# A change to a kernel

A Trainium2 kernel in Tile for eight cores. Each change is traced through the code before it is run; then its result is given, and at the end why.

## The inputs

From the reference program:

~~~python
D_MODEL = 1024
BATCH = 1
SEQ = 1024
DEPTH = 2
N_MIXERS = 2
FOX_HEADS = 16
FOX_HEAD_DIM = D_MODEL // FOX_HEADS
Q_BLOCK = 128
SSM_D_INNER = 2 * D_MODEL
SSM_HEAD_DIM = 64
SSM_HEADS = SSM_D_INNER // SSM_HEAD_DIM
SSM_GROUPS = 8
SSM_HEADS_PER_GROUP = SSM_HEADS // SSM_GROUPS
SSM_STATE = 128
SSM_CONV = 4
SSM_CHUNK = 128
SSM_CONV_DIM = SSM_D_INNER + 2 * SSM_GROUPS * SSM_STATE
SSM_IN_DIM = SSM_D_INNER + SSM_CONV_DIM + SSM_HEADS
D_FF = 4 * D_MODEL
LN_EPS = 1e-5
RMS_EPS = 1e-5
kernel_name = 'hybrid_fox_ssd_sqrelu_deepnorm_adaln'
_drawn_inputs = setup_float32
def setup_float32(seed: int = 0) -> dict:
    key = jax.random.key(0)
    ks = jax.random.split(key, 24)
    n_a = (DEPTH + 1) // 2
    n_b = DEPTH // 2
    beta = (8.0 * DEPTH) ** -0.25
    f32 = jnp.float32
    def nrm(k, shape, fan_in, s=1.0):
        return jax.random.normal(k, shape, f32) * (s * fan_in ** -0.5)
    def small(k, shape, s=0.02):
        return jax.random.normal(k, shape, f32) * s
    dt0 = jnp.exp(jax.random.uniform(ks[17], (n_b, SSM_HEADS), f32, np.log(1e-3), np.log(1e-1)))
    dt_bias = dt0 + jnp.log(-jnp.expm1(-dt0))
    a_log = jnp.log(jax.random.uniform(ks[18], (n_b, SSM_HEADS), f32, 1.0, 16.0))
    return {
        'x': jax.random.normal(ks[0], (BATCH, SEQ, D_MODEL), f32),
        'c': jax.random.normal(ks[1], (BATCH, D_MODEL), f32),
        'ada_w': nrm(ks[2], (DEPTH, D_MODEL, 6 * D_MODEL), D_MODEL, 0.1),
        'ada_b': small(ks[3], (DEPTH, 6 * D_MODEL), 0.01),
        'ln_mix_g': 1.0 + small(ks[4], (DEPTH, D_MODEL)),
        'ln_mix_b': small(ks[5], (DEPTH, D_MODEL)),
        'ln_mlp_g': 1.0 + small(ks[6], (DEPTH, D_MODEL)),
        'ln_mlp_b': small(ks[7], (DEPTH, D_MODEL)),
        'mlp_w1': nrm(ks[8], (DEPTH, D_MODEL, D_FF), D_MODEL),
        'mlp_w2': nrm(ks[9], (DEPTH, D_FF, D_MODEL), D_FF, beta),
        'fox_w_in': nrm(ks[10], (n_a, D_MODEL, 3 * D_MODEL + FOX_HEADS), D_MODEL),
        'fox_b_f': 2.0 + small(ks[11], (n_a, FOX_HEADS), 0.1),
        'fox_w_o': nrm(ks[12], (n_a, D_MODEL, D_MODEL), D_MODEL, beta),
        'ssm_w_in': nrm(ks[13], (n_b, D_MODEL, SSM_IN_DIM), D_MODEL),
        'ssm_conv_w': nrm(ks[14], (n_b, SSM_CONV, SSM_CONV_DIM), SSM_CONV),
        'ssm_conv_b': small(ks[15], (n_b, SSM_CONV_DIM)),
        'ssm_dt_bias': dt_bias,
        'ssm_a_log': a_log,
        'ssm_d': 1.0 + small(ks[16], (n_b, SSM_HEADS)),
        'ssm_norm_w': 1.0 + small(ks[19], (n_b, SSM_D_INNER)),
        'ssm_w_out': nrm(ks[20], (n_b, SSM_D_INNER, D_MODEL), SSM_D_INNER, beta),
    }
def setup_float32(seed=0):
    import zlib
    import numpy as np
    out = dict(_drawn_inputs(seed))
    spreads = {}
    factors = {'ada_b': 3.74, 'fox_b_f': 5.192, 'ssm_conv_b': 5.975, 'ssm_d': 8.0, 'ssm_norm_w': 8.0}
    for name, (base, spread) in spreads.items():
        noise = np.random.default_rng([zlib.crc32(name.encode()), seed]).standard_normal(out[name].shape)
        drawn = base * np.exp(spread * noise) if base else spread * noise
        out[name] = __import__('jax').numpy.asarray(drawn.astype(out[name].dtype))
    for name, factor in factors.items():
        out[name] = (out[name] * factor).astype(out[name].dtype)
    return out
def setup_inputs():
    return {k: jnp.asarray(v).astype(jnp.bfloat16) for k, v in setup_float32(0).items()}
~~~

## The kernel

This version passes the check below. Parts that the changes do not touch are left out, as marked.

~~~python
from concourse import mybir
import concourse.bass as bass
F32 = mybir.dt.float32
BF = mybir.dt.bfloat16
A = mybir.AluOpType
ACT = mybir.ActivationFunctionType
X = mybir.AxisListType.X
NEG = -1.0e30
ALPHA = float(4.0 ** 0.25)
# ... lines 10 to 15 stand in the diff
    nc = tc.nc
    G = [list(range(8))]
    nosync = mybir.DependencyInfo(mybir.DependencyClass.NoSync, mybir.DependencyReason.SCHED_ONLY)
    dep = mybir.DependencyInfo(mybir.DependencyClass.Sync, mybir.DependencyReason.DATA)
    pid_sp = nc.sync.partition_id()
    pid_v = nc.vector.partition_id()
    def bc(ap, shape):
        return ap.to_broadcast(shape)
    specs = []
    def colspecs(src, ncols, width=256):
# ... lines 26 to 30 left out
    idx = {}
    def mark(name):
        idx[name] = len(specs)
# ... lines 34 to 37 left out
    order = [8, 9, 10, 11, 0, 1, 2, 3, 4, 5, 6, 7, 12, 13, 14, 15]
# ... lines 39 to 42 left out
    mark("wz2"); colspecs(wsrc[:, 1024:2048], 1024)
    mark("wout")
    for kc in range(2):
        colspecs(ins["ssm_w_out"][0][kc * 1024:(kc + 1) * 1024, :], 1024)
    mark("w1_1"); colspecs(ins["mlp_w1"][1], 4096)
# ... lines 48 to 53 stand in the diff
        lnp = es.enter_context(tc.sbuf_pool(name="lnp", bufs=1))
        hpool = es.enter_context(tc.sbuf_pool(name="hp", bufs=1))
        pp = es.enter_context(tc.psum_pool(name="ps", bufs=4))
        pp2 = es.enter_context(tc.psum_pool(name="ps2", bufs=2))
        def psA(dt=F32):
            return pp.tile([128, 512 if dt == F32 else 1024], dt, name="psA", tag="psA")
        def psB():
            return pp2.tile([128, 1024], F32, name="psB", tag="psB")
        wt = []
        winst = []
        def wchunk(i):
            while len(wt) < min(len(specs), i + LOOK):
                src, kk, wd = specs[len(wt)]
                t = wpool.tile([128, kk, wd], BF, name="w", tag="w")
                ins_ = nc.sync.dma_start(out=t[:], in_=src)
                if len(winst) >= DEPTH:
                    tc.add_manual_dep(ins_.ins, winst[-DEPTH].ins.name, dep, reason="pace")
                winst.append(ins_)
                wt.append(t)
            return wt[i]
        l0 = ExitStack()
        p0 = l0.enter_context(tc.sbuf_pool(name="l0", bufs=1))
        def load(out, in_, big=False):
            i_ = nc.sync.dma_start(out=out, in_=in_)
            if big:
                if len(winst) >= 2:
                    tc.add_manual_dep(i_.ins, winst[-2].ins.name, dep, reason="pace")
                winst.append(i_)
# ... lines 82 to 85 left out
        rowB = cst.tile([96, 128], BF, name="rowB")
# ... lines 87 to 93 left out
        wqk = wpool.tile([128, 8, 2, 128], BF, name="w", tag="w")
# ... lines 95 to 109 left out
        for i in range(5):
            t = wpool.tile([128, 8, 256], BF, name="w", tag="w")
            l, base = (0, pid_sp * 512 + 2048 + i * 256) if i < 2 else (1, pid_sp * 768 + (i - 2) * 256)
            load(t[:], ins["ada_w"][l].rearrange("(k p) n -> p k n", p=128)[:, :, bass.ds(base, 256)], True)
            aw2.append(t)
        rowC = cst.tile([128, 128], BF, name="rowC")
        load(rowC[:], ins["ssm_conv_w"][0].rearrange("t (k p) -> (t k) p", p=128))
        normb = cst.tile([128, 2048], BF, name="normb")
# ... lines 118 to 123 stand in the diff
        load(alogb[:], ins["ssm_a_log"][:, :].to_broadcast([128, 32]))
        dskb = cst.tile([128, 32], BF, name="dskb")
# ... lines 126 to 131 stand in the diff
        triu = cst.tile([128, 128], F32, name="triu")
        nc.vector.memset(triu[:], 1.0)
        nc.gpsimd.affine_select(out=triu[:], in_=triu[:], compare_op=A.is_ge, fill=0.0, base=0, pattern=[[1, 128]], channel_multiplier=-1)
# ... lines 135 to 140 left out
        strict = cst.tile([128, 128], BF, name="strict")
# ... lines 142 to 145 left out
        onesb = cst.tile([128, 128], BF, name="onesb")
# ... lines 147 to 149 left out
        dum = cst.tile([128, 1], F32, name="dum")
# ... lines 151 to 154 left out
        triub = cst.tile([128, 128], BF, name="triub")
# ... lines 156 to 160 left out
        nc.vector.memset(epst[:], EPS)
        cT = psA(BF)
# ... lines 163 to 188 stand in the diff
            for k in range(8):
# ... lines 190 to 206 stand in the diff
        vbps = psA()
        for k in range(8):
            nc.tensor.matmul(vbps[:, 0:130], bc(shb[:, k:k + 1], [128, 128]), wv[:, k, :], start=(k == 0), stop=(k == 7))
# ... lines 210 to 222 left out
        def vproj(r0, n):
            ps = psA()
            for r in range(n):
                for k in range(8):
                    nc.tensor.matmul(ps[:, r * 130:(r + 1) * 130], xT[:, k, (r0 + r) * 128:(r0 + r + 1) * 128], wvs[:, k, :], start=(r == 0 and k == 0), stop=(r == n - 1 and k == 7))
            pv = ps[:, 0:n * 130].rearrange("p (r c) -> p r c", c=130)
            nc.vector.tensor_tensor(out=ff[:, :, r0:r0 + n].rearrange("p h r -> p r h"), in0=pv[:, :, 128:130], in1=bc(vb[:, 128:130].unsqueeze(1), [128, n, 2]), op=A.add)
# ... lines 230 to 245 stand in the diff
                nc.tensor.matmul(bps[:, j:j + 1], wqk[:, k, j, :], shb[:, k:k + 1], start=(k == 0), stop=(k == 7))
        bqk = p0.tile([128, 2], F32, name="bqk")
# ... lines 248 to 257 stand in the diff
            for k in range(8):
                nc.tensor.matmul(ps[:], wqks[:, k, j, :], xT[:, k, sl], start=(k == 0), stop=(k == 7))
            for h in range(2):
                hs = slice(h * 64, (h + 1) * 64)
                if j == 0:
                    nc.vector.tensor_scalar(out=qa[0:64, h, sl], in0=ps[hs, :], scalar1=bqk[hs, 0:1], scalar2=0.125, op0=A.add, op1=A.mult)
                else:
# ... lines 265 to 271 stand in the diff
        cps = psA()
        nc.tensor.matmul(cps[:, 0:16], trim1[:], lf[:], start=True, stop=False)
# ... lines 274 to 325 left out
        def pav(Q):
# ... lines 327 to 338 left out
            tp = psA(BF)
# ... lines 340 to 343 left out
        def modpart(j0, n, c0, name):
# ... lines 345 to 348 left out
            m2 = cst.tile([128, n], F32, name="m2" + name)
            nc.vector.tensor_copy(m2[:], ps[:, 0:n])
            m2g = cst.tile([128, 8, n], F32, name="m2g" + name)
            with tc.collective(replica_groups=G, shared_outs=[m2g[:]], sems=1) as cc:
                cc.remote_dma_broadcast_einops(m2g[:], m2[:], remote_sem=cc.sems[0], repeat="R p f -> S p R f")
# ... lines 354 to 356 left out
        lnc = {}
# ... lines 358 to 379 left out
        def seq(text):
            for w in text.split():
                if w[0] == "a":
                    p1t(int(w[1]), int(w[2]))
                elif w[0] == "b":
                    p2t(int(w[1]), int(w[2]))
                elif w[0] == "m":
                    maxrow(int(w[1]))
                else:
                    pav(int(w[1]))
        qkproj(1, 0)
        seq("a20 a21 a30 a31")
        qkproj(1, 1)
        lT = psA(BF)
# ... lines 394 to 403 stand in the diff
        def proj_res(name, kk, rhs_of, g, xr):
            rs = lnp.tile([128, 8, 2, 128], BF, name="rs", tag="rs")
            st = psB()
            per = kk // 8
            for cg in range(4):
                ps = psA()
                for bb in range(2):
# ... lines 411 to 416 left out
                    nc.vector.scalar_tensor_tensor(out=rs[:, b, 0, :], in0=ps[:, bb * 128:(bb + 1) * 128], scalar=g[:, b:b + 1], in1=xr[:, b, :], op0=A.mult, op1=A.add)
                    nc.scalar.activation(rs[:, b, 1, :], rs[:, b, 0, :], ACT.Square)
                    if b == 3:
# ... lines 420 to 426 stand in the diff
            nc.vector.tensor_copy(mean[:, 0, :], st[:, 0:128])
            nc.vector.tensor_tensor(out=msq[:], in0=mean[:, 0, :], in1=mean[:, 0, :], op=A.mult)
# ... lines 429 to 447 stand in the diff
                nc.gpsimd.tensor_scalar(out=xr[:, b, :], in0=xh[:, b, :], scalar1=c[2][:, b:b + 1], scalar2=c[3][:, b:b + 1], op0=A.mult, op1=A.add)
            return xr
        def mlp(l, uT):
# ... lines 451 to 457 stand in the diff
            ws = [wchunk(w1 + i) for i in range(6)]
            for k in range(8):
                for f in range(12):
                    nc.tensor.matmul(pss[f // 4][:, (f % 4) * 128:(f % 4 + 1) * 128], ws[f // 2][:, k, (f % 2) * 128:(f % 2 + 1) * 128], uT[:, k, :],
# ... lines 462 to 464 left out
            for f4 in range(3, 8):
                ps = psA()
                for f in range(4):
                    w = wchunk(w1 + f4 * 2 + f // 2)
                    for k in range(8):
                        nc.tensor.matmul(ps[:, f * 128:(f + 1) * 128], w[:, k, (f % 2) * 128:(f % 2 + 1) * 128], uT[:, k, :], start=(k == 0), stop=(k == 7))
                act(f4, ps)
            return hT
        rs, st = proj_res("wo", 8, lambda k: recvo[:, k, :], gate[0, 0], xres)
# ... lines 474 to 516 stand in the diff
        dA = p1.tile([128, 32], F32, name="dA")
        nc.vector.scalar_tensor_tensor(out=dA[:], in0=dt[:, :, 0], scalar=-1.0, in1=aex[:], op0=A.mult, op1=A.mult)
# ... lines 519 to 565 stand in the diff
            for i, b in enumerate(blocks):
# ... lines 567 to 580 stand in the diff
                g = c * 2 + gg
# ... lines 582 to 599 stand in the diff
            for i in range(4):
                nc.tensor.transpose(tp[:, i * 128:(i + 1) * 128], cv[:, i, :], ident[:])
# ... lines 602 to 647 stand in the diff
            cc.wait_inc(cc.sems[0], 16, acquire=[recvS[:]])
        sendP = p1.tile([128, 8, 256], BF, name="sendP", tag="tc")
        recvP = p1.tile([128, 8, 256], BF, name="recvP")
        nc.gpsimd.memset(sendP[:, 0, :], 0.0)
        Hs = {}
        nc.gpsimd.tensor_copy(sendP[:, 1, :], recvS[:, 0, 0:256])
        for c in range(2, 8):
            Hs[c] = p1.tile([128, 256], F32, name="H", tag="H", bufs=4)
            for h in range(4):
                hd = slice(h * 64, h * 64 + 64)
                prev = recvS[:, 0, hd] if c == 2 else Hs[c - 1][:, hd]
                scan_i = nc.vector.scalar_tensor_tensor(out=Hs[c][:, hd], in0=prev, scalar=recvS[:, c - 1, 256 + 2 * h:258 + 2 * h].bitcast(F32), in1=recvS[:, c - 1, hd], op0=A.mult, op1=A.add)
            cast_i = nc.gpsimd.tensor_copy(sendP[:, c, :], Hs[c][:])
        with tc.collective(replica_groups=G, shared_outs=[recvP[:]], sems=1) as cc:
            cc.remote_dma_broadcast_einops(recvP[:], sendP[:], remote_sem=cc.sems[0], rearrange="R p S f -> S p R f")
# ... lines 663 to 676 stand in the diff
        zz = zproj(2)
        zact(2, zz)
        for c in range(2):
            ps = psA()
# ... lines 681 to 699 stand in the diff
            i_ = nc.gpsimd.tensor_tensor(out=EZ[:, hs], in0=zsv[:, hs], in1=bc(Ee[:, hs, :], [128, 8, 64]), op=A.mult)
            if c >= 2:
# ... lines 702 to 708 stand in the diff
                h = c * 8 + i
                nc.tensor.matmul(ps[:, i * 64:(i + 1) * 64], LT[:, h, :], xdt[:, h, :], start=False, stop=(i == 7))
            nc.vector.tensor_tensor(out=YZ[:, c * 512:(c + 1) * 512], in0=ps[:], in1=zs[:, c * 512:(c + 1) * 512], op=A.mult)
# ... lines 712 to 715 left out
        ynT = p1.tile([128, 16, 128], BF, name="ynT", tag="td")
        accs = [psB(), psB()]
        rs = lnp.tile([128, 8, 2, 128], BF, name="rs", tag="rs")
        yos = []
        def yoff(c):
            ps = psA()
            for gg in range(2):
# ... lines 723 to 733 stand in the diff
            for gg in range(2):
# ... lines 735 to 740 stand in the diff
                yn = p1.tile([128, 256], BF, name="yn", tag="yn", bufs=4)
                nc.vector.scalar_tensor_tensor(out=yn[:], in0=yg[:, g * 256:(g + 1) * 256], scalar=rr[:, g:g + 1], in1=normb[:, g * 256:(g + 1) * 256], op0=A.mult, op1=A.mult)
# ... lines 743 to 749 stand in the diff
                acc = accs[b // 4][:, (b % 4) // 2 * 512 + (b % 2) * 128:(b % 4) // 2 * 512 + (b % 2 + 1) * 128]
                w = wchunk(idx["wout"] + (c // 2) * 4 + b // 2)
                for kk in range(4):
                    nc.tensor.matmul(acc, w[:, (c % 2) * 4 + kk, (b % 2) * 128:(b % 2 + 1) * 128], ynT[:, c * 4 + kk, :],
                                     start=(c == 0 and kk == 0 and b % 2 == 0), stop=(c == 3 and kk == 3 and b % 2 == 1))
                if c == 3 and b % 2 == 1:
                    for b_ in (b - 1, b):
                        acc = accs[b_ // 4][:, (b_ % 4) // 2 * 512 + (b_ % 2) * 128:(b_ % 4) // 2 * 512 + (b_ % 2 + 1) * 128]
# ... lines 758 to 774 stand in the diff
        xrow = p1.tile([128, 1024], BF, name="xrow")
        nc.vector.tensor_copy(xrow[:, 0:512], tp[:, 0:512])
        nc.scalar.copy(xrow[:, 512:1024], tp[:, 512:1024])
# ... lines 778 to 784 left out
~~~

## The check

Each version is built for the chip and then run in the instruction-level simulator with its race detector on. The run must end, and the outputs must be finite and agree with the reference within bounds. A version can fail by a data race, a semaphore race, a deadlock, NaN or inf, wrong values, a read of memory that it has not written, or a refusal by the build. The simulator fills memory that was never written with NaN and refuses most reads of bytes that still belong to an earlier tile. Tile gives a tile its slot at its first write; tiles of one tag take their slots in the order in which the code first writes them, while other ready work may be reordered; a deadlock over slots is found when the kernel is built.

## Change 1, to the kernel above

~~~diff
--- before.py
+++ after.py
@@ -10,6 +10,7 @@
 EPS = 1e-5
 LOOK = 18
 DEPTH = 3
+WARM = 8
 def input_shard_spec():
     return {}
 def kernel(tc, ins, outs):
@@ -48,6 +49,7 @@
     mark("w2_1"); colspecs(ins["mlp_w2"][1], 1024)
     from contextlib import ExitStack
     es = ExitStack()
+    ET = mybir.EngineType
     with es:
         wpool = es.enter_context(tc.sbuf_pool(name="wring", bufs=20))
         cst = es.enter_context(tc.sbuf_pool(name="cst", bufs=1))
@@ -118,6 +120,8 @@
         load(normb[:], ins["ssm_norm_w"][:, :].to_broadcast([128, 2048]))
         rowCb = cst.tile([32, 128], BF, name="rowCb")
         load(rowCb[:], ins["ssm_conv_b"][0].rearrange("(k p) -> k p", p=128))
+        cbrow = cst.tile([1, 1024], BF, name="cbrow")
+        load(cbrow[:], ins["ssm_conv_b"][:, 1024:2048])
         dtbrow = cst.tile([1, 32], BF, name="dtbrow")
         load(dtbrow[:], ins["ssm_dt_bias"][:, :])
         alogb = cst.tile([128, 32], BF, name="alogb")
@@ -126,6 +130,7 @@
         load(dskb[:], ins["ssm_d"][:, :].to_broadcast([128, 32]))
         wdt = cst.tile([128, 8, 32], BF, name="wdt")
         load(wdt[:], wsrc.rearrange("(k p) n -> p k n", p=128)[:, :, 6144:6176])
+        es.enter_context(tc.manual_schedule(engines={ET.PE, ET.DVE, ET.Activation}))
         ident = cst.tile([128, 128], BF, name="ident")
         nc.vector.memset(ident[:], 1.0)
         nc.gpsimd.affine_select(out=ident[:], in_=ident[:], compare_op=A.is_equal, fill=0.0, base=0, pattern=[[-1, 128]], channel_multiplier=1)
@@ -163,26 +168,20 @@
         nc.tensor.transpose(cT[:, 0:8], c8[:], ident[0:8, 0:8])
         cond = cst.tile([128, 8], BF, name="cond")
         nc.scalar.activation(cond[:], cT[:, 0:8], ACT.Silu)
-        bT = psA(BF)
-        nc.tensor.transpose(bT[:, 0:96], rowB[:], ident[0:96, 0:96])
-        modT = cst.tile([128, 96], F32, name="modT")
-        nc.vector.tensor_copy(modT[:], bT[:, 0:96])
         m1ps = psA()
         for j in range(2):
             for k in range(8):
                 nc.tensor.matmul(m1ps[:, j:j + 1], aw1[:, k, j * 128:(j + 1) * 128], cond[:, k:k + 1], start=(k == 0), stop=(k == 7))
+        bT = psA(BF)
+        nc.tensor.transpose(bT[:, 0:96], rowB[:], ident[0:96, 0:96])
         m1 = cst.tile([128, 2], F32, name="m1")
         nc.vector.tensor_copy(m1[:], m1ps[:, 0:2])
+        modT = cst.tile([128, 96], F32, name="modT")
+        nc.vector.tensor_copy(modT[:], bT[:, 0:96])
         m1g = cst.tile([128, 8, 2], F32, name="m1g")
         with tc.collective(replica_groups=G, shared_outs=[m1g[:]], sems=1) as cc:
             cc.remote_dma_broadcast_einops(m1g[:], m1[:], remote_sem=cc.sems[0], repeat="R p f -> S p R f")
             cc.wait_inc(cc.sems[0], 16, acquire=[m1g[:]])
-        mod1 = cst.tile([128, 16], F32, name="mod1")
-        nc.vector.tensor_tensor(out=mod1[:], in0=m1g[:].rearrange("p r j -> p (r j)"), in1=modT[:, 0:16], op=A.add)
-        sc1 = cst.tile([128, 8], F32, name="sc1")
-        nc.vector.tensor_scalar(out=sc1[:], in0=mod1[:, 8:16], scalar1=1.0, scalar2=None, op0=A.add)
-        shb = cst.tile([128, 8], BF, name="shb")
-        mod1_i = nc.vector.tensor_copy(shb[:], mod1[:, 0:8])
         xT = p0.tile([128, 8, 1024], BF, name="xT")
         def xtr(r):
             tp = psA(BF)
@@ -190,17 +189,21 @@
                 nc.tensor.transpose(tp[:, k * 128:(k + 1) * 128], xs_[r][:, k * 128:(k + 1) * 128], ident[:])
             src = tp[:].rearrange("p (k t) -> p k t", k=8)
             if r % 2 == 0:
-                i_ = nc.vector.tensor_copy(xT[:, :, r * 128:(r + 1) * 128], src)
-                if r:
-                    tc.add_manual_dep(i_.ins, mod1_i.ins.name, nosync, reason="order")
+                nc.vector.tensor_copy(xT[:, :, r * 128:(r + 1) * 128], src)
             else:
                 nc.scalar.copy(xT[:, :, r * 128:(r + 1) * 128], src)
         xtr(0)
         xtr(1)
+        mod1 = cst.tile([128, 16], F32, name="mod1")
+        nc.vector.tensor_tensor(out=mod1[:], in0=m1g[:].rearrange("p r j -> p (r j)"), in1=modT[:, 0:16], op=A.add)
+        sc1 = cst.tile([128, 8], F32, name="sc1")
+        nc.vector.tensor_scalar(out=sc1[:], in0=mod1[:, 8:16], scalar1=1.0, scalar2=None, op0=A.add)
+        shb = cst.tile([128, 8], BF, name="shb")
+        nc.vector.tensor_copy(shb[:], mod1[:, 0:8])
         wqks = p0.tile([128, 8, 2, 128], BF, name="wqks")
         wvs = p0.tile([128, 8, 130], BF, name="wvs")
         for k in range(8):
-            if k % 2 == 0:
+            if k < 5:
                 nc.vector.tensor_scalar(out=wvs[:, k, :], in0=wv[:, k, :], scalar1=sc1[:, k:k + 1], scalar2=None, op0=A.mult)
             else:
                 nc.scalar.activation(wvs[:, k, :], wv[:, k, :], ACT.Copy, scale=sc1[:, k:k + 1])
@@ -230,16 +233,15 @@
             for h in range(2):
                 nc.vector.tensor_tensor(out=va[:, r0:r0 + n, h, 0:64], in0=pv[:, :, h * 64:(h + 1) * 64],
                                         in1=bc(vb[:, h * 64:(h + 1) * 64].unsqueeze(1), [128, n, 64]), op=A.add)
-        vproj(0, 2)
         xtr(2)
         xtr(3)
-        vproj(2, 2)
+        vproj(0, 2)
         xtr(4)
         xtr(5)
-        vproj(4, 2)
+        vproj(2, 2)
         xtr(6)
         xtr(7)
-        vproj(6, 2)
+        vproj(4, 2)
         bps = psA()
         for j in range(2):
             for k in range(8):
@@ -248,10 +250,9 @@
         nc.vector.tensor_copy(bqk[:], bps[:, 0:2])
         for j in range(2):
             for k in range(8):
-                if k % 2 == 0:
-                    nc.gpsimd.tensor_scalar(out=wqks[:, k, j, :], in0=wqk[:, k, j, :], scalar1=sc1[:, k:k + 1], scalar2=None, op0=A.mult)
-                else:
-                    nc.vector.tensor_scalar(out=wqks[:, k, j, :], in0=wqk[:, k, j, :], scalar1=sc1[:, k:k + 1], scalar2=None, op0=A.mult)
+                eng = nc.gpsimd if k >= 5 else nc.vector
+                eng.tensor_scalar(out=wqks[:, k, j, :], in0=wqk[:, k, j, :], scalar1=sc1[:, k:k + 1], scalar2=None, op0=A.mult)
+        vproj(6, 2)
         def qkproj(hf, j):
             ps = psA()
             sl = slice(hf * 512, (hf + 1) * 512)
@@ -265,7 +266,8 @@
                     nc.scalar.activation(ka[0:64, h, sl], ps[hs, :], ACT.Identity, bias=bqk[hs, 1:2])
         lf = p0.tile([128, 16], F32, name="lf")
         nc.scalar.activation(lf[:], ff[:].rearrange("p h b -> p (h b)"), ACT.Softplus, scale=-1.0)
-        nc.scalar.activation(dum[:], lf[:, 0:1], ACT.Exp, scale=-1.0)
+        aex = cst.tile([128, 32], F32, name="aex")
+        nc.scalar.activation(aex[:], alogb[:], ACT.Exp)
         qkproj(0, 0)
         inc = p0.tile([128, 16], F32, name="inc")
         nc.vector.tensor_tensor_scan(out=inc[:], data0=seg0[:].rearrange("p h b -> p (h b)"), data1=lf[:], initial=0.0, op0=A.mult, op1=A.add)
@@ -394,10 +396,10 @@
         nc.tensor.transpose(lT[:, 0:64], rowL[:], ident[0:64, 0:64])
         lnT = cst.tile([128, 64], F32, name="lnT")
         nc.scalar.copy(lnT[:], lT[:, 0:64])
-        seq("m1 a60 a61 b10 b11 b12")
+        seq("m1")
         modpart(0, 4, 16, "a")
         lnconst(0, 0)
-        seq("a70 b13 a71 a40 m3 v1 b30 b31 a41 b32 b33 a50 b34 b35 a51 b36 a00 m2 b37 a01 b20 v3 b21 a10 b22 a11 b23 m0 b24 b25 b00 b01 v2 v0")
+        seq("a60 a61 b10 b11 a70 b12 b13 a71 a40 m3 v1 b30 b31 a41 b32 b33 a50 b34 b35 a51 b36 a00 m2 b37 a01 b20 v3 b21 a10 b22 a11 b23 m0 b24 b25 b00 b01 v2 v0")
         with tc.collective(replica_groups=G, shared_outs=[recvo[:]], sems=1) as cc:
             cc.remote_dma_broadcast_einops(recvo[:], sendo[:], remote_sem=cc.sems[0], rearrange="R p S f -> S p R f")
             cc.wait_inc(cc.sems[0], 16, acquire=[recvo[:]])
@@ -420,7 +422,12 @@
                         nc.scalar.activation(dum[:], rs[:, b, 1, 0:1], ACT.Abs_reciprocal_sqrt, bias=epst[:])
                     nc.tensor.matmul(st[:, 0:256], onesd[:], rs[:, b].rearrange("p j t -> p (j t)"), start=(b == 0), stop=(b == 7))
             return rs, st
-        def norm(rs, st):
+        def warm(rs):
+            ps = psA()
+            for i in range(WARM):
+                nc.tensor.matmul(ps[:], ident[:], rs[:, 0:2].rearrange("p b j t -> p (b j t)"), start=True, stop=True)
+        def norm(rs, st, c, out, off=0, hsend=None):
+            warm(rs)
             msq = lnp.tile([128, 128], F32, name="msq")
             mean = lnp.tile([128, 1, 128], F32, name="mean")
             rstd = lnp.tile([128, 1, 128], F32, name="rstd")
@@ -429,19 +436,29 @@
             nc.vector.tensor_tensor(out=msq[:], in0=st[:, 128:256], in1=msq[:], op=A.subtract)
             nc.scalar.activation(rstd[:, 0, :], msq[:], ACT.Abs_reciprocal_sqrt, bias=epst[:])
             t = lnp.tile([128, 8, 128], F32, name="lnt")
-            xh = lnp.tile([128, 8, 128], BF, name="xh", tag="xh", bufs=2)
-            nc.vector.tensor_tensor(out=t[:, 0:3], in0=rs[:, 0:3, 0, :], in1=bc(mean[:], [128, 3, 128]), op=A.subtract)
-            for a, b in ((0, 1), (1, 3), (3, 5), (5, 8)):
-                if a >= 3:
-                    nc.vector.tensor_tensor(out=t[:, a:b], in0=rs[:, a:b, 0, :], in1=bc(mean[:], [128, b - a, 128]), op=A.subtract)
+            xh = lnp.tile([128, 8, 128], BF, name="xh", tag="xh")
+            if hsend is not None:
+                t3 = lnp.tile([128, 8, 3], F32, name="t3")
+                nc.vector.tensor_tensor(out=t3[:], in0=rs[:, :, 0, 125:128], in1=bc(mean[:, :, 125:128], [128, 8, 3]), op=A.subtract)
+            nc.vector.tensor_tensor(out=t[:, 0:2], in0=rs[:, 0:2, 0, :], in1=bc(mean[:], [128, 2, 128]), op=A.subtract)
+            if hsend is not None:
+                nc.vector.tensor_tensor(out=t3[:], in0=t3[:], in1=bc(rstd[:, :, 125:128], [128, 8, 3]), op=A.mult)
+                nc.vector.tensor_tensor(out=t3[:], in0=t3[:], in1=bc(c[0][:].unsqueeze(2), [128, 8, 3]), op=A.mult)
+                nc.vector.tensor_tensor(out=hsend[:].rearrange("p (k t) -> p k t", k=8), in0=t3[:], in1=bc(c[1][:].unsqueeze(2), [128, 8, 3]), op=A.add)
+            def aff(b, dve):
+                if dve:
+                    nc.vector.tensor_scalar(out=out[:, b, off:off + 128], in0=xh[:, b, :], scalar1=c[0][:, b:b + 1], scalar2=c[1][:, b:b + 1], op0=A.mult, op1=A.add)
+                else:
+                    nc.scalar.activation(out[:, b, off:off + 128], xh[:, b, :], ACT.Identity, scale=c[0][:, b:b + 1], bias=c[1][:, b:b + 1])
+            nc.vector.tensor_tensor(out=xh[:, 0:2], in0=t[:, 0:2], in1=bc(rstd[:], [128, 2, 128]), op=A.mult)
+            aff(0, True)
+            aff(1, False)
+            for a, b in ((2, 4), (4, 8)):
+                nc.vector.tensor_tensor(out=t[:, a:b], in0=rs[:, a:b, 0, :], in1=bc(mean[:], [128, b - a, 128]), op=A.subtract)
                 nc.vector.tensor_tensor(out=xh[:, a:b], in0=t[:, a:b], in1=bc(rstd[:], [128, b - a, 128]), op=A.mult)
+                for k in range(a, b):
+                    aff(k, k % 2 == 0)
             return xh
-        def affine(xh, c, out, off):
-            for b in range(8):
-                if b % 8 in (2, 4, 6):
-                    nc.scalar.activation(out[:, b, off:off + 128], xh[:, b, :], ACT.Identity, scale=c[0][:, b:b + 1], bias=c[1][:, b:b + 1])
-                else:
-                    nc.vector.tensor_scalar(out=out[:, b, off:off + 128], in0=xh[:, b, :], scalar1=c[0][:, b:b + 1], scalar2=c[1][:, b:b + 1], op0=A.mult, op1=A.add)
         def resid(xh, c):
             xr = lnp.tile([128, 8, 128], F32, name="xres", tag="xres")
             for b in range(8):
@@ -451,7 +468,7 @@
             hT = hpool.tile([128, 32, 128], BF, name="hT", tag="hT")
             w1 = idx[f"w1_{l}"]
             def act(f4, ps):
-                hr = hpool.tile([128, 512], BF, name="hr", tag="hr", bufs=3)
+                hr = hpool.tile([128, 512], BF, name="hr", tag="hr", bufs=2)
                 nc.scalar.activation(hr[:], ps[:], ACT.Relu)
                 nc.vector.tensor_tensor(out=hT[:, f4 * 4:(f4 + 1) * 4, :].rearrange("p f t -> p (f t)"), in0=hr[:], in1=hr[:], op=A.mult)
             pss = [psA() for _ in range(3)]
@@ -474,43 +491,44 @@
         modpart(4, 6, 48, "b")
         for lw in ((0, 1), (1, 0), (1, 1)):
             lnconst(*lw)
-        aex = cst.tile([128, 32], F32, name="aex")
-        nc.scalar.activation(aex[:], alogb[:], ACT.Exp)
         cwp = psA(BF)
         nc.tensor.transpose(cwp[:, 0:128], rowC[:], ident[:])
         nc.tensor.transpose(cwp[:, 128:160], rowCb[:], ident[0:32, 0:32])
         cw = cst.tile([128, 160], F32, name="cw")
         nc.vector.tensor_copy(cw[:], cwp[:, 0:160])
-        xh = norm(rs, st)
         uT = lnp.tile([128, 8, 128], BF, name="uT")
-        affine(xh, lnc[0, 0], uT, 0)
+        xh = norm(rs, st, lnc[0, 0], uT)
         xres = resid(xh, lnc[0, 0])
         l0.close()
         l1 = ExitStack()
         p1 = l1.enter_context(tc.sbuf_pool(name="l1", bufs=1))
-        diag = p1.tile([128, 4, 8, 128], BF, name="diag")
+        diag = p1.tile([128, 4, 16, 128], BF, name="diag")
         for t in range(4):
-            for b0 in range(0, 8, 4):
+            for b0 in range(0, 16, 4):
+                o = t * 32 + (8 + b0 if b0 < 8 else 16 + b0)
                 nc.gpsimd.tensor_tensor(out=diag[:, t, b0:b0 + 4, :], in0=bc(ident[:].unsqueeze(1), [128, 4, 128]),
-                                        in1=bc(cw[:, t * 32 + 24 + b0:t * 32 + 28 + b0].unsqueeze(2), [128, 4, 128]), op=A.mult)
+                                        in1=bc(cw[:, o:o + 4].unsqueeze(2), [128, 4, 128]), op=A.mult)
         hT = mlp(0, uT)
         rs, st = proj_res("w2_0", 32, lambda k: hT[:, k, :], gate[0, 1], xres)
-        xh = norm(rs, st)
         uS = p1.tile([128, 8, 131], BF, name="uS")
-        affine(xh, lnc[0, 1], uS, 3)
         halo = p1.tile([128, 9, 24], BF, name="halo")
         hsend = p1.tile([128, 24], BF, name="hsend")
         nc.gpsimd.memset(halo[:, 0, :], 0.0)
-        nc.vector.tensor_copy(hsend[:].rearrange("p (k t) -> p k t", k=8), uS[:, :, 128:131])
+        xh = norm(rs, st, lnc[0, 1], uS, 3, hsend)
         with tc.collective(replica_groups=G, shared_outs=[halo[:, 1:9, :]], sems=1) as cc:
             cc.remote_dma_broadcast_einops(halo[:, 1:9, :], hsend[:], remote_sem=cc.sems[0], repeat="R p f -> S p R f")
             cc.wait_inc(cc.sems[0], 16, acquire=[halo[:, 1:9, :]])
-        halo_i = nc.vector.tensor_copy(uS[:, :, 0:3], halo[:, bass.ds(pid_v, 1), :].rearrange("p o (k t) -> p (o k) t", k=8))
         xres = resid(xh, lnc[0, 1])
+        zs = p1.tile([128, 2048], BF, name="zs")
         dps = psA()
+        zp = psB()
+        wz = [wchunk(idx["wz"] + i) for i in range(4)]
         for k in range(8):
             nc.tensor.matmul(dps[:, 0:32], uS[:, k, 3:131], wdt[:, k, :], start=(k == 0), stop=False)
-        nc.tensor.matmul(dps[:, 0:32], onesb[0:1, :], dtbrow[:], start=False, stop=True)
+            if k == 7:
+                nc.tensor.matmul(dps[:, 0:32], onesb[0:1, :], dtbrow[:], start=False, stop=True)
+            for c in range(4):
+                nc.tensor.matmul(zp[:, c * 256:(c + 1) * 256], uS[:, k, 3:131], wz[c][:, k, :], start=(k == 0 and c % 2 == 0), stop=(k == 7 and c % 2 == 1))
         dt = p1.tile([128, 32, 1], F32, name="dt")
         nc.scalar.activation(dt[:, :, 0], dps[:, 0:32], ACT.Softplus)
         nc.scalar.activation(dum[:], dt[:, 0, :], ACT.Exp, scale=-1.0)
@@ -519,47 +537,34 @@
         dAs = p1.tile([128, 2, 32], BF, name="dAs")
         nc.vector.tensor_copy(dAs[:, 0], dA[:])
         nc.vector.tensor_tensor(out=dAs[:, 1], in0=dA[:], in1=dAs[:, 0], op=A.subtract)
-        zs = p1.tile([128, 2048], BF, name="zs")
-        def zproj(c, ps=None):
-            ps = psA()[:] if ps is None else ps
+        def zproj(c):
+            ps = psA()
             for cc2 in range(2):
-                w = wchunk(idx["wz" if c < 2 else "wz2"] + (c % 2) * 2 + cc2)
+                w = wchunk(idx["wz2"] + (c % 2) * 2 + cc2)
                 for k in range(8):
                     nc.tensor.matmul(ps[:, cc2 * 256:(cc2 + 1) * 256], uS[:, k, 3:131], w[:, k, :], start=(k == 0 and cc2 == 0), stop=(k == 7 and cc2 == 1))
-            return ps
+            return ps[:]
         def zact(c, ps):
-            return nc.scalar.activation(zs[:, c * 512:(c + 1) * 512], ps, ACT.Silu)
-        zp = psB()
-        zproj(0, zp[:, 0:512])
+            nc.scalar.activation(zs[:, c * 512:(c + 1) * 512], ps, ACT.Silu)
         cs = psA()
         nc.tensor.matmul(cs[:, 0:32], triu[:], dA[:], start=True, stop=False)
         nc.tensor.matmul(cs[:, 32:64], onesf[:], dA[:], start=False, stop=True)
         cst_ = p1.tile([128, 64], F32, name="cst_")
-        nc.vector.tensor_copy(cst_[:], cs[:, 0:64])
         Ee = p1.tile([128, 32, 1], F32, name="Ee")
-        nc.scalar.activation(Ee[:, :, 0], cst_[:, 0:32], ACT.Exp)
         dtot = p1.tile([128, 32], F32, name="dtot")
-        nc.scalar.activation(dtot[:], cst_[:, 32:64], ACT.Exp)
         wst = p1.tile([128, 32, 1], F32, name="wst")
-        nc.vector.tensor_tensor(out=wst[:, :, 0], in0=cst_[:, 32:64], in1=cst_[:, 0:32], op=A.subtract)
-        nc.scalar.activation(wst[:, :, 0], wst[:, :, 0], ACT.Exp)
-        nc.vector.tensor_tensor(out=wst[:, :, 0], in0=wst[:, :, 0], in1=dt[:, :, 0], op=A.mult)
-        zproj(1, zp[:, 512:1024])
         LT = hpool.tile([128, 32, 128], BF, name="hT", tag="hT")
-        for g in range(8):
-            MMs = []
+        MMs = {}
+        def mm(g):
             for j, eng in ((0, nc.vector), (1, nc.gpsimd)):
-                MM = p1.tile([128, 4, 128], BF, name="MM", tag=f"MM{j}", bufs=5)
-                i_ = eng.tensor_tensor(out=MM[:], in0=bc(triub[:].unsqueeze(1), [128, 4, 128]), in1=bc(dAs[:, j, g * 4:g * 4 + 4].unsqueeze(2), [128, 4, 128]), op=A.mult)
-                if j == 0 and g > 4:
-                    tc.add_manual_dep(i_.ins, halo_i.ins.name, nosync, reason="order")
-                MMs.append(MM)
+                MM = p1.tile([128, 4, 128], BF, name="MM", tag=f"MM{j}", bufs=3)
+                eng.tensor_tensor(out=MM[:], in0=bc(triub[:].unsqueeze(1), [128, 4, 128]), in1=bc(dAs[:, j, g * 4:g * 4 + 4].unsqueeze(2), [128, 4, 128]), op=A.mult)
+                MMs[g, j] = MM
+        def lt(g):
             ps = psA()
             for j in range(2):
-                nc.tensor.matmul(ps[:], strict[:], MMs[j][:].rearrange("p h l -> p (h l)"), start=(j == 0), stop=(j == 1))
-            lt_i = nc.scalar.activation(LT[:, g * 4:g * 4 + 4, :].rearrange("p h l -> p (h l)"), ps[:], ACT.Exp)
-        for c in range(2):
-            tc.add_manual_dep(zact(c, zp[:, c * 512:(c + 1) * 512]).ins, lt_i.ins.name, nosync, reason="order")
+                nc.tensor.matmul(ps[:], strict[:], MMs[g, j][:].rearrange("p h l -> p (h l)"), start=(j == 0), stop=(j == 1))
+            nc.scalar.activation(LT[:, g * 4:g * 4 + 4, :].rearrange("p h l -> p (h l)"), ps[:], ACT.Exp)
         def xproj(blocks):
             ps = psA()
             n = len(blocks)
@@ -567,14 +572,14 @@
                 w = wchunk(idx["wx"] + order.index(b // 2))
                 for k in range(8):
                     nc.tensor.matmul(ps[:, i * 131:(i + 1) * 131], w[:, k, (b % 2) * 128:(b % 2 + 1) * 128], uS[:, k, :], start=(k == 0 and i == 0), stop=(k == 7 and i == n - 1))
-            return [ps[:, i * 131:(i + 1) * 131] for i in range(n)]
+            return ps
         xs = p1.tile([128, 2048], BF, name="xs", tag="tb")
         Br = p1.tile([128, 1024], BF, name="Br")
         BT = p1.tile([128, 8, 128], BF, name="BT")
         xw = p1.tile([128, 2048], BF, name="xw", tag="ta")
+        xbT = p1.tile([128, 16, 131], BF, name="xbT")
         sendS = p1.tile([128, 8, 264], BF, name="sendS", tag="tc")
-        recvS = p1.tile([128, 8, 264], BF, name="recvS")
-        nc.vector.tensor_copy(sendS[:, :, 256:264].bitcast(F32), dtot[:].rearrange("p (s h) -> p s h", s=8))
+        recvS = p1.tile([128, 8, 264], BF, name="recvS", tag="tr")
         def states(c):
             ps = psA()
             for gg in range(2):
@@ -582,18 +587,34 @@
                 nc.tensor.matmul(ps[:, gg * 256:(gg + 1) * 256], Br[:, g * 128:(g + 1) * 128], xw[:, g * 256:(g + 1) * 256], start=(gg == 0), stop=(gg == 1))
             nc.scalar.copy(sendS[:, c * 2:c * 2 + 2, 0:256], ps[:].rearrange("p (g d) -> p g d", g=2))
         src = {}
+        accs = {}
         cvs = {}
-        def conv(grp):
+        def proj(b0, n):
+            ps = xproj(list(range(b0, b0 + n)))
+            for i in range(n):
+                src[b0 + i] = ps[:, i * 131:(i + 1) * 131]
+        def projE(b0, n, dve):
+            ps = xproj(list(range(b0, b0 + n)))
+            o = b0 - 8 if b0 < 16 else b0 - 16
+            (nc.vector.tensor_copy if dve else nc.scalar.copy)(xbT[:, o:o + n, :].rearrange("p b t -> p (b t)"), ps[:, 0:n * 131])
+        def taps(grp):
             acc = p1.tile([128, 4, 128], F32, name="acc", tag="acc", bufs=2)
-            for i in range(4):
-                b = grp * 4 + i
-                x_ = src.pop(b)
-                nc.scalar.activation(acc[:, i, :], x_[:, 0:128], ACT.Identity, scale=cw[:, b:b + 1], bias=cw[:, 128 + b:129 + b])
+            bl = [grp * 4 + i for i in range(4)]
+            for i, b in enumerate(bl):
+                nc.scalar.activation(acc[:, i, :], src[b][:, 0:128], ACT.Identity, scale=cw[:, b:b + 1], bias=cw[:, 128 + b:129 + b])
+            for i0 in (0, 2):
                 for t in range(1, 4):
-                    nc.vector.scalar_tensor_tensor(out=acc[:, i, :], in0=x_[:, t:t + 128], scalar=cw[:, t * 32 + b:t * 32 + b + 1], in1=acc[:, i, :], op0=A.mult, op1=A.add)
+                    for i in (i0, i0 + 1):
+                        b = bl[i]
+                        nc.vector.scalar_tensor_tensor(out=acc[:, i, :], in0=src[b][:, t:t + 128], scalar=cw[:, t * 32 + b:t * 32 + b + 1], in1=acc[:, i, :], op0=A.mult, op1=A.add)
+            accs[grp] = acc
+        def silu(grp):
             cv = BT[:, grp * 4 - 16:grp * 4 - 12, :] if grp >= 4 else p1.tile([128, 4, 128], BF, name="cv", tag="cv", bufs=2)[:]
-            nc.scalar.activation(cv, acc[:], ACT.Silu)
+            nc.scalar.activation(cv, accs[grp][:], ACT.Silu)
             cvs[grp] = cv
+        def weigh(c, x_):
+            nc.vector.tensor_tensor(out=xw[:, c * 512:(c + 1) * 512].rearrange("p (h d) -> p h d", h=8), in0=x_.rearrange("p (h d) -> p h d", h=8),
+                                    in1=bc(wst[:, c * 8:(c + 1) * 8, :], [128, 8, 64]), op=A.mult)
         def rows(grp):
             cv = cvs[grp]
             tp = psA(BF)
@@ -602,46 +623,70 @@
             if grp >= 4:
                 nc.scalar.copy(Br[:, (grp - 4) * 512:(grp - 3) * 512], tp[:, 0:512])
             else:
-                c = grp
-                nc.vector.tensor_tensor(out=xw[:, c * 512:(c + 1) * 512].rearrange("p (h d) -> p h d", h=8), in0=tp[:, 0:512].rearrange("p (h d) -> p h d", h=8),
-                                        in1=bc(wst[:, c * 8:(c + 1) * 8, :], [128, 8, 64]), op=A.mult)
-                nc.scalar.copy(xs[:, c * 512:(c + 1) * 512], tp[:, 0:512])
-        seqb = list(range(16, 24)) + list(range(0, 16))
-        def proj_to(n):
-            while proj_to.pos < n:
-                bl = seqb[proj_to.pos:proj_to.pos + 3]
-                for b, x_ in zip(bl, xproj(bl)):
-                    src[b] = x_
-                proj_to.pos += len(bl)
-        proj_to.pos = 0
-        proj_to(6)
-        conv(4)
-        proj_to(9)
-        conv(5)
-        proj_to(12)
+                weigh(grp, tp[:, 0:512])
+                nc.scalar.copy(xs[:, grp * 512:(grp + 1) * 512], tp[:, 0:512])
+        def crows(grp):
+            ps = psA()
+            o = grp * 4 - 8
+            for i in range(4):
+                for t in range(4):
+                    nc.tensor.matmul(ps[:, i * 128:(i + 1) * 128], xbT[:, o + i, t:t + 128], diag[:, t, o + i, :], start=(t == 0 and i == 0), stop=False)
+            nc.tensor.matmul(ps[:], onesb[0:1, :], cbrow[0:1, o * 128:o * 128 + 512], start=False, stop=True)
+            nc.scalar.activation(xs[:, grp * 512:(grp + 1) * 512], ps[:], ACT.Silu)
+            weigh(grp, xs[:, grp * 512:(grp + 1) * 512])
+        mm(0)
+        nc.vector.tensor_copy(cst_[:], cs[:, 0:64])
+        nc.vector.tensor_tensor(out=wst[:, :, 0], in0=cst_[:, 32:64], in1=cst_[:, 0:32], op=A.subtract)
+        nc.scalar.activation(Ee[:, :, 0], cst_[:, 0:32], ACT.Exp)
+        nc.scalar.activation(dtot[:], cst_[:, 32:64], ACT.Exp)
+        nc.scalar.activation(wst[:, :, 0], wst[:, :, 0], ACT.Exp)
+        nc.vector.tensor_copy(uS[:, :, 0:3], halo[:, bass.ds(pid_v, 1), :].rearrange("p o (k t) -> p (o k) t", k=8))
+        mm(1)
+        proj(16, 3)
+        lt(0)
+        mm(2)
+        nc.vector.tensor_tensor(out=wst[:, :, 0], in0=wst[:, :, 0], in1=dt[:, :, 0], op=A.mult)
+        nc.vector.tensor_copy(sendS[:, :, 256:264].bitcast(F32), dtot[:].rearrange("p (s h) -> p s h", s=8))
+        lt(1)
+        proj(19, 3)
+        mm(3)
+        lt(2)
+        taps(4)
+        mm(4)
+        lt(3)
+        proj(22, 2)
+        mm(5)
+        lt(4)
+        taps(5)
+        mm(6)
+        lt(5)
+        proj(0, 3)
+        mm(7)
+        lt(6)
+        lt(7)
+        proj(3, 3)
+        zact(0, zp[:, 0:512])
+        zact(1, zp[:, 512:1024])
+        silu(4)
+        silu(5)
+        taps(0)
         rows(4)
-        conv(0)
-        proj_to(15)
+        proj(6, 2)
         rows(5)
-        proj_to(18)
-        conv(1)
+        silu(0)
+        taps(1)
+        projE(8, 3, False)
         rows(0)
-        proj_to(21)
-        conv(2)
+        silu(1)
+        projE(11, 3, False)
         states(0)
         rows(1)
-        proj_to(24)
-        conv(3)
+        crows(2)
+        projE(14, 2, True)
         states(1)
-        rows(2)
-        xbT = p1.tile([128, 8, 131], BF, name="xbT")
-        def cproj(b0, n):
-            bl = xproj(list(range(24 + b0, 24 + b0 + n)))
-            for i, x_ in enumerate(bl):
-                (nc.vector.tensor_copy if (b0 + i) % 2 else nc.scalar.copy)(xbT[:, b0 + i, :], x_)
-        cproj(0, 3)
+        crows(3)
+        projE(24, 3, False)
         states(2)
-        rows(3)
         states(3)
         with tc.collective(replica_groups=G, shared_outs=[recvS[:]], sems=1) as cc:
             cc.remote_dma_broadcast_einops(recvS[:], sendS[:], remote_sem=cc.sems[0], rearrange="R p S f -> S p R f")
@@ -663,14 +708,14 @@
             cc.wait_inc(cc.sems[0], 16, acquire=[recvP[:]])
         CT = p1.tile([128, 8, 128], BF, name="CT")
         CB = p1.tile([128, 8, 128], BF, name="CB")
-        cproj(3, 3)
-        cproj(6, 2)
+        projE(27, 3, False)
+        projE(30, 2, False)
         for c in range(2):
             ps = psA()
             for i in range(4):
                 b = c * 4 + i
                 for t in range(4):
-                    nc.tensor.matmul(ps[:, i * 128:(i + 1) * 128], diag[:, t, b, :], xbT[:, b, t:t + 128], start=(t == 0 and i == 0), stop=(t == 3 and i == 3))
+                    nc.tensor.matmul(ps[:, i * 128:(i + 1) * 128], diag[:, t, 8 + b, :], xbT[:, 8 + b, t:t + 128], start=(t == 0 and i == 0), stop=(t == 3 and i == 3))
             for i in range(4):
                 b = c * 4 + i
                 nc.scalar.activation(CT[:, b, :], ps[:, i * 128:(i + 1) * 128], ACT.Silu, bias=cw[:, 152 + b:153 + b])
@@ -681,19 +726,20 @@
             for i in range(4):
                 g = c * 4 + i
                 nc.tensor.matmul(ps[:, i * 128:(i + 1) * 128], BT[:, g, :], CT[:, g, :], start=(i == 0), stop=(i == 3))
-            i_ = nc.vector.tensor_tensor(out=CB[:, c * 4:(c + 1) * 4, :], in0=ps[:].rearrange("p (g l) -> p g l", g=4), in1=bc(triub[:].unsqueeze(1), [128, 4, 128]), op=A.mult)
-            tc.add_manual_dep(i_.ins, scan_i.ins.name, nosync, reason="order")
+            nc.vector.tensor_tensor(out=CB[:, c * 4:(c + 1) * 4, :], in0=ps[:].rearrange("p (g l) -> p g l", g=4), in1=bc(triub[:].unsqueeze(1), [128, 4, 128]), op=A.mult)
         zz = zproj(3)
         zact(3, zz)
         xdt = p1.tile([128, 32, 64], BF, name="xdt", tag="td")
-        xD = p1.tile([128, 32, 64], BF, name="xD")
+        xD = p1.tile([128, 32, 64], BF, name="xD", tag="ta")
         EZ = p1.tile([128, 32, 64], BF, name="EZ")
-        YZ = p1.tile([128, 2048], BF, name="YZ", tag="ta")
+        YZ = p1.tile([128, 2048], BF, name="YZ", tag="tr")
         xsv = xs[:].rearrange("p (h d) -> p h d", h=32)
         zsv = zs[:].rearrange("p (h d) -> p h d", h=32)
         for c in range(4):
             hs = slice(c * 8, c * 8 + 8)
             nc.gpsimd.tensor_tensor(out=xdt[:, hs], in0=xsv[:, hs], in1=bc(dt[:, hs, :], [128, 8, 64]), op=A.mult)
+        for c in range(4):
+            hs = slice(c * 8, c * 8 + 8)
             nc.gpsimd.tensor_tensor(out=xD[:, hs], in0=xsv[:, hs], in1=bc(dskb[:, hs].unsqueeze(2), [128, 8, 64]), op=A.mult)
         for c in range(4):
             hs = slice(c * 8, c * 8 + 8)
@@ -702,7 +748,11 @@
                 tc.add_manual_dep(i_.ins, cast_i.ins.name, nosync, reason="order")
         for c in range(4):
             for g in (2 * c, 2 * c + 1):
-                nc.vector.tensor_tensor(out=LT[:, g * 4:(g + 1) * 4, :], in0=LT[:, g * 4:(g + 1) * 4, :], in1=bc(CB[:, g:g + 1, :], [128, 4, 128]), op=A.mult)
+                eng = nc.vector if c != 3 else nc.gpsimd
+                i_ = eng.tensor_tensor(out=LT[:, g * 4:(g + 1) * 4, :], in0=LT[:, g * 4:(g + 1) * 4, :], in1=bc(CB[:, g:g + 1, :], [128, 4, 128]), op=A.mult)
+                if c == 3:
+                    tc.add_manual_dep(i_.ins, cast_i.ins.name, nosync, reason="order")
+        for c in range(4):
             ps = psA()
             nc.tensor.matmul(ps[:], ident[:], xD[:, c * 8:(c + 1) * 8, :].rearrange("p h d -> p (h d)"), start=True, stop=False)
             for i in range(8):
@@ -723,11 +773,9 @@
                 g = c * 2 + gg
                 nc.tensor.matmul(ps[:, gg * 256:(gg + 1) * 256], CT[:, g, :], recvP[:, g, :], start=(gg == 0), stop=(gg == 1))
             yos.append(ps)
-        yoff(0)
-        for c in range(4):
+        tps = {}
+        def gate1(c):
             cl = slice(c * 512, (c + 1) * 512)
-            if c < 3:
-                yoff(c + 1)
             yo = p1.tile([128, 512], BF, name="yo", tag="yo", bufs=2)
             nc.vector.tensor_tensor(out=yo[:], in0=yos[c][:], in1=EZ[:, c * 8:(c + 1) * 8].rearrange("p h d -> p (h d)"), op=A.mult)
             nc.vector.tensor_tensor(out=yg[:, cl], in0=yo[:], in1=YZ[:, cl], op=A.add)
@@ -735,6 +783,7 @@
                 g = c * 2 + gg
                 nc.scalar.activation(sqd[:], yg[:, g * 256:(g + 1) * 256], ACT.Square, accum_out=ss[:, g:g + 1])
             nc.scalar.activation(rr[:, 2 * c:2 * c + 2], ss[:, 2 * c:2 * c + 2], ACT.Abs_reciprocal_sqrt, scale=1.0 / 256.0, bias=epst[:])
+        def gate2(c):
             tp = psA(BF)
             for gg in range(2):
                 g = c * 2 + gg
@@ -743,7 +792,24 @@
                 for i in range(2):
                     j = gg * 2 + i
                     nc.tensor.transpose(tp[:, j * 128:(j + 1) * 128], yn[:, i * 128:(i + 1) * 128], ident[:])
-            nc.scalar.copy(ynT[:, c * 4:(c + 1) * 4, :].rearrange("p k t -> p (k t)"), tp[:, 0:512])
+            tps[c] = tp
+        def gate3(c):
+            nc.scalar.copy(ynT[:, c * 4:(c + 1) * 4, :].rearrange("p k t -> p (k t)"), tps[c][:, 0:512])
+        yoff(0)
+        yoff(1)
+        gate1(0)
+        gate1(1)
+        gate2(0)
+        gate3(0)
+        yoff(2)
+        gate1(2)
+        for c in range(4):
+            if c < 3:
+                gate2(c + 1)
+                gate3(c + 1)
+            if c == 0:
+                yoff(3)
+                gate1(3)
             if c == 3:
                 st = psA()
             for b in range(8):
@@ -758,17 +824,15 @@
                         nc.vector.scalar_tensor_tensor(out=rs[:, b_, 0, :], in0=acc, scalar=gate[1, 0][:, b_:b_ + 1], in1=xres[:, b_, :], op0=A.mult, op1=A.add)
                         nc.scalar.activation(rs[:, b_, 1, :], rs[:, b_, 0, :], ACT.Square)
                         nc.tensor.matmul(st[:, 0:256], onesd[:], rs[:, b_].rearrange("p j t -> p (j t)"), start=(b_ == 0), stop=(b_ == 7))
-        xh = norm(rs, st)
         uT = lnp.tile([128, 8, 128], BF, name="uT")
-        affine(xh, lnc[1, 0], uT, 0)
+        xh = norm(rs, st, lnc[1, 0], uT)
         xres = resid(xh, lnc[1, 0])
         l1.close()
         p1 = es.enter_context(tc.sbuf_pool(name="l2", bufs=1))
         hT = mlp(1, uT)
         rs, st = proj_res("w2_1", 32, lambda k: hT[:, k, :], gate[1, 1], xres)
-        xh = norm(rs, st)
         xf = p1.tile([128, 8, 128], BF, name="xf")
-        affine(xh, lnc[1, 1], xf, 0)
+        norm(rs, st, lnc[1, 1], xf)
         tp = psA(BF)
         for b in range(8):
             nc.tensor.transpose(tp[:, b * 128:(b + 1) * 128], xf[:, b, :], ident[:])
~~~

### Trace

1. Hunks in order.
 - `WARM`, `ET`, and `cbrow` [1,1024] BF (2 KiB) with its load.
 - `manual_schedule` on PE, DVE and Activation, which fixes their code order.
 - bT after m1ps; mod1/sc1/shb after xtr(0), xtr(1); wvs and wqks engine splits; vproj one step later; aex earlier.
 - seq string split after "m1"; warm(); norm absorbs affine and writes hsend; xh 2→1 buffers, hr 3→2.
 - diag 8→16 blocks; zproj(0), zproj(1) folded into the dps loop (zp, a psB tile).
 - The LT and conv stage becomes mm, lt, proj, projE, taps, silu, rows, crows; MM 5→3 buffers; xbT 8→16; recvS and YZ share "tr"; xw and xD share "ta".
 - LT*CB for c=3 on gpsimd; output stage split into gate1, gate2, gate3.

2. Front part. shb is now written after xtr(1); its first printed reader is the vbps matmul, later in code. sc1 precedes the wvs loop. m1ps and bT are separate psA tiles, each copied at once. Each vproj still follows the xtr pair that fills its xT columns: vproj(0,2) reads rows 0-1, vproj(6,2) rows 6-7 after xtr(7). wqks k=0..4 on DVE and 5..7 on gpsimd covers all eight, all in SBUF. aex reads alogb, loaded earlier, and its later reader dA finds the same name. These hold.

3. Attention order. The tiles inside p1t, p2t, maxrow and pav are left out, so their slot cycle under a fixed order cannot be traced. Visible: the a/b order is unchanged; modpart and lnconst now come before a60. m2 is produced earlier in code, so no printed cycle arises.

4. norm. warm() streams rs[:,0:2] as 2*2*128=512 columns of bf16 against ident, into one psA bank; rs blocks 0 and 1 are written, both j. The result is never read. In layer 1 `st` is psA too, so two of four slots are used. t and xh cover 0:2, 2:4, 4:8; aff covers 0..7 at off:off+128; for uS, 3:131. Is hsend still the old data? Token columns 125:128 of rs with off 3 are uS columns 128:131: the same tokens, in float32 until the last rounding. mean[:, :, 125:128] is [128,1,3], broadcast to [128,8,3]; c[0] is indexed by b in 0..7, which fits unsqueeze(2) to [128,8,1], though its allocation is left out. With one xh buffer, the next norm waits for the gpsimd resid, whose output proj_res, or the `wout` loop ahead of the norm with lnc[1, 0], reads anyway before that norm.

5. dps/zp loop. zp is two banks: c=0,1 in the first, c=2,3 in the second. At k=0, c=0 starts bank one; c=1 has start false and finds its bits cleared, so it overwrites, as the Trainium skill's PSUM page describes for disjoint columns. c=2 starts bank two. Stops fall at k=7, c=1 and 3. dps is another bank. All four wz chunks are held together: wchunk(wz+3) asks for chunk wz+20, whose slot among 20 is wz+0's. That DMA waits for wz+0's matmuls, which need only wz+0..3, already requested. No cycle.

6. psA in the new stage, four slots, taken from the free pool. dps, cs, P16 and lt0 fill four. lt1 takes the slot of dps, read by Softplus earlier on ACT. P19 takes that of cs, copied to cst_ on DVE right after mm(0). lt2 takes lt0's after its Exp. taps(4) reads P16 and P19 (block 19). Is lt3 stuck with P16, P19, lt2 held? lt1's slot is free after its Exp, which precedes. P22 takes P16's after taps(4), or an lt slot; lt4 follows. taps(5) reads blocks 20-23 from P19 and P22, both issued. lt5 takes an lt slot. Then P0, lt6, lt7, P3: the lt slots free through ACT Exps that stand before taps(0). taps(0) reads 0..3 from P0 and P3; rows(4), P6, rows(5) need at most P3, P6 and two more. taps(1) then frees P3 and P6 before projE(8). Every release sits earlier in code than the request that needs it.

7. MM, three buffers per tag. mm(3) needs lt(0)'s matmuls, already in PE order behind proj(16,3), which needs the halo copy; that DVE copy precedes mm(1). mm(7) needs lt(4), printed earlier. Each lt(g) follows its mm(g). acc, two buffers: taps(0) first writes on ACT after silu(4), taps(1) after silu(5). cv: silu(0) and silu(1) fill two.

8. Weight chunk order: blocks 16-23, 0-7, 8-15, 24-31 match `order`; zproj(2) and zproj(3) use wz2+0..3. Monotone, so the ring is consumed in load order.

9. crows. diag offset o: b0=0→8, 4→12, 8→24, 12→28. crows(2): o=0, conv channel 1024, matching cbrow column 0; crows(3): o=4, cbrow 512:1024. xbT: projE(8,11,14) fill 0..7, projE(24,27,30) fill 8..15. crows(2) needs 0..3, filled by projE(8), projE(11); crows(3) needs 4..7, filled by projE(14). The product is tokens by channels: xbT[k, t:t+128] as stationary, diag as moving. One start per bank; the K=1 bias matmul stops it. onesb row 0 carries the bias to all 128 tokens, if onesb holds ones, as in its old use with dtbrow. The C branch reads diag and xbT at 8+b: blocks 24..31. weigh reads the xs just written by ACT. states(2) and states(3) follow their crows.

10. Shared tags. "tr": YZ is first written by DVE after the scans that read recvS; the gpsimd read of recvS is an accessor too, so release waits for it. "ta": xD waits for states(3), issued before. `accs` is rebound from dict to list, but taps and silu are not called after that.

11. LT for c=3 on gpsimd: all operands in SBUF, ordered after cast_i on the same engine, and cast_i depends on DVE scans placed before. No DVE instruction between scans and YZ c=3 is needed by it except CB, which precedes in code. PE's YZ matmuls follow.

12. gates. yoff(0), yoff(1), then gate1 frees both; gate2(0) tp is copied by gate3(0). yoff(3) and gate1(3) come before gate2(2), gate2(3). ACT gate3(0) waits for transposes that precede yoff(2) on PE, so no crossing. ynT for c is written before its matmuls. accs take both psB slots, zp having been read by zact(0) and zact(1).

13. Space in l1: +8192 diag, +2096 xbT, +2048 cbrow, +96 t3, −4096 xD, −4096 MM, −2048 xh, −1024 hr: about +1.2 KiB. The total cannot be formed; growth is small.

14. Weighing. No printed line yields a race, stale read or wrong index. What remains is a slot cycle under fixed order in the left-out attention helpers, or a small space overrun. The riskiest new access is taps(4) reading P16 and P19 while lt tiles pass through the other slots; it closes by `lt(0)` and `lt(1)` Exps standing before it on ACT. The forecast is a pass.

Verdict before the run: it passes the check (chance of passing: 82 in 100).

### Result

The version produced NaN or inf.

~~~text
concourse.bass_interp.WorkerFailure: Worker process crashed during simulation: 8 (exit code 1)
Worker 8 raised bass_rust.NonfiniteError: sendS_1984 has 128 nan elements, 0.3787878787878788%
~~~

## Trying a fix

The message counts 128 NaN in sendS_1984, 0.3787878787878788%, hence 33792 = 128 * 264 elements: one destination's slice, likely one element per partition. All 264 columns are written. By the arithmetic alone, a NaN dt would also reach wst and 64 state columns. The line `sendS[:, :, 256:264].bitcast(F32)` stores dtot as float32 in a bfloat16 tile that is sent as bfloat16. A low half from 0x7f81 to 0x7fff, or 0xff81 to 0xffff, is then a NaN, though the decay is finite; onesf gives every partition the same total, hence 128. The old bits escaped by luck. The new `aff` split between DVE and ACT in norm likely moved uS, dt and these low bits. A repair has to send values finite in bfloat16 with enough precision: a rounded part and its remainder, added after receipt. This fits the same eight columns; rearranging norm would only draw other bits.

~~~diff
--- before.py
+++ after.py
@@ -647,5 +647,6 @@
         mm(2)
         nc.vector.tensor_tensor(out=wst[:, :, 0], in0=wst[:, :, 0], in1=dt[:, :, 0], op=A.mult)
-        nc.vector.tensor_copy(sendS[:, :, 256:264].bitcast(F32), dtot[:].rearrange("p (s h) -> p s h", s=8))
+        nc.vector.tensor_copy(sendS[:, :, 256:260], dtot[:].rearrange("p (s h) -> p s h", s=8))
+        nc.vector.tensor_tensor(out=sendS[:, :, 260:264], in0=dtot[:].rearrange("p (s h) -> p s h", s=8), in1=sendS[:, :, 256:260], op=A.subtract)
         lt(1)
         proj(19, 3)
@@ -697,4 +698,5 @@
         Hs = {}
         nc.gpsimd.tensor_copy(sendP[:, 1, :], recvS[:, 0, 0:256])
+        nc.vector.tensor_tensor(out=dtot[:].rearrange("p (s h) -> p s h", s=8), in0=recvS[:, :, 256:260], in1=recvS[:, :, 260:264], op=A.add)
         for c in range(2, 8):
             Hs[c] = p1.tile([128, 256], F32, name="H", tag="H", bufs=4)
@@ -702,5 +704,5 @@
                 hd = slice(h * 64, h * 64 + 64)
                 prev = recvS[:, 0, hd] if c == 2 else Hs[c - 1][:, hd]
-                scan_i = nc.vector.scalar_tensor_tensor(out=Hs[c][:, hd], in0=prev, scalar=recvS[:, c - 1, 256 + 2 * h:258 + 2 * h].bitcast(F32), in1=recvS[:, c - 1, hd], op0=A.mult, op1=A.add)
+                scan_i = nc.vector.scalar_tensor_tensor(out=Hs[c][:, hd], in0=prev, scalar=dtot[:, (c - 1) * 4 + h:(c - 1) * 4 + h + 1], in1=recvS[:, c - 1, hd], op0=A.mult, op1=A.add)
             cast_i = nc.gpsimd.tensor_copy(sendP[:, c, :], Hs[c][:])
         with tc.collective(replica_groups=G, shared_outs=[recvP[:]], sems=1) as cc:
~~~

Both sent parts of a finite decay are finite bfloat16 numbers, and their sum keeps about 16 significant bits. dtot is free after the send copies and has one column per sender and head, so no space is added. The added DVE reads of recvS wait for the collective and stand before the scans in the fixed order. What remains is a fault behind this stop, such as wrong values in the later gate stages. Chance of passing: 83 in 100.

The patched version passed the check.

The run confirms that sending a rounded part and its remainder passes; it does not show that the `aff` split re-drew the bits, and the patched version was not run on a chip. The patch only quiets the check, since the decays that it replaces were finite: the message can hold no raw float32 halves. The attempt's "A repair has to" is too strict: a float32 tile for the decays, exchanged as `m1` and `m2` are, would also be a repair. It gives up decay precision below about 16 significant bits and puts one more DVE add before the scans. No other printed transfer carries a bitcast.

## Why change 1 failed

In an exchange like this one, a source that is sent as bfloat16 is tested as bfloat16, so float32 bits in its BF tile must also be finite as bf16. Over eight cores and 32 heads, roughly uniform low bits would fail about 63% of versions; the passing kernel was protected only by its bits.

On a chip the copy moves bytes and the receiver bitcasts them back to the same fp32, so only the checker objects.

The trace in hindsight. No step visited the `sendS[:, :, 256:264].bitcast(F32)` line. Step 1 omitted that it moved, and step 10 treated `recvS` only as a slot holder. The declaration `sendS = p1.tile([128, 8, 264], BF, ...)` beside the bitcast was the thing to read.

Step 4 checked the coverage of `aff` but not its engines: `b % 8 in (2, 4, 6)` on ACT became odd blocks on ACT. That likely changes the rounding of `uS`, and the Trainium skill's ScalarE page gives that engine's scale and bias as one multiply-add with a single rounding. The earlier pass therefore said nothing about the new low halves.

Step 14 was false in naming a slot cycle or a small space overrun as all that remains: it weighed races, stale reads and indices, and no step weighed NaN. Step 3's "the a/b order is unchanged" is also false, though unrelated to the failure: the old strings run `b11 b12` and then `a70 b13`, the new one runs `b11 a70 b12 b13`. Step 9 is wrong in a detail that did no harm: `projE(14, 2, True)` fills only blocks 6 and 7 of `xbT`, and the blocks 4 and 5 that `crows(3)` also reads come from `projE(11, 3, False)`. The space sum of step 13 (1168 bytes) holds on recount.

To carry over. Where fp32 bits ride in a bf16 tile through a checked transfer, count the values and the chance that a low half reads as NaN, and re-judge it in any change that alters rounding upstream, even if the bitcast line itself only moves.
